# A change to a kernel

A Trainium2 kernel in raw Bass. Each change is traced through the code before it is run; then its result is given, and at the end why.

## The inputs

From the reference program:

~~~python
D_MODEL = 2048
BATCH = 1
SEQ = 256
DEPTH = 1
HEAD_DIM = 64
D_MIX = D_MODEL
N_MIX_HEADS = D_MIX // HEAD_DIM
N_CONV_GROUPS = N_MIX_HEADS // 4
N_FOX_HEADS = (N_MIX_HEADS - N_CONV_GROUPS) // 2
N_NSA_HEADS = N_MIX_HEADS - N_CONV_GROUPS - N_FOX_HEADS
NSA_GROUP = 4
N_NSA_KV = N_NSA_HEADS // NSA_GROUP
D_FOX = N_FOX_HEADS * HEAD_DIM
D_NSA = N_NSA_HEADS * HEAD_DIM
D_NSA_KV = N_NSA_KV * HEAD_DIM
D_CONV = N_CONV_GROUPS * HEAD_DIM
IN_SPLITS = (D_FOX, D_FOX, D_FOX, N_FOX_HEADS,
             D_NSA, D_NSA_KV, D_NSA_KV, D_NSA_KV, D_NSA_KV, D_NSA_KV, D_NSA_KV, 3 * N_NSA_HEADS,
             D_CONV, D_CONV)
D_IN = sum(IN_SPLITS)
D_FF = 4 * D_MODEL
Q_BLOCK = 128
CMP_LEN = 32
CMP_STRIDE = 16
SEL_LEN = 64
N_SEL = 16
WINDOW = 512
CONV_WIDTH = 31
N_BUCKETS = 32
MAX_DISTANCE = 128
EPS = 1e-6
NEG = -1e30
BIG = 1e9
kernel_name = "hybrid_fox_nsa_conformer_adaln_trunk"
_drawn_inputs = setup_inputs
def setup_inputs(seed: int = 0) -> dict:
    key = jax.random.key(seed)
    ks = jax.random.split(key, 24)
    n = jax.random.normal
    f32 = jnp.float32
    L, Dh = CMP_LEN, HEAD_DIM
    return {
        "x": n(ks[0], (BATCH, SEQ, D_MODEL), f32),
        "c": n(ks[1], (BATCH, D_MODEL), f32),
        "w_mod": n(ks[2], (DEPTH, D_MODEL, 6 * D_MODEL), f32) * (0.5 * D_MODEL ** -0.5),
        "b_mod": n(ks[3], (DEPTH, 6 * D_MODEL), f32) * 0.02,
        "norm1_g": 1.0 + 0.05 * n(ks[4], (DEPTH, D_MODEL), f32),
        "w_in": n(ks[5], (DEPTH, D_MODEL, D_IN), f32) * D_MODEL ** -0.5,
        "b_f": jax.random.uniform(ks[6], (DEPTH, N_FOX_HEADS), f32, 3.0, 6.0),
        "w_cmp_k": n(ks[7], (DEPTH, L, Dh, Dh), f32) * (L * Dh) ** -0.5,
        "w_cmp_v": n(ks[8], (DEPTH, L, Dh, Dh), f32) * (L * Dh) ** -0.5,
        "pos_cmp": n(ks[9], (DEPTH, L, Dh), f32) * 0.5,
        "conv_w": n(ks[10], (DEPTH, CONV_WIDTH, D_CONV), f32) * CONV_WIDTH ** -0.5,
        "conv_b": n(ks[11], (DEPTH, D_CONV), f32) * 0.02,
        "conv_ln_g": 1.0 + 0.05 * n(ks[12], (DEPTH, D_CONV), f32),
        "conv_ln_b": n(ks[13], (DEPTH, D_CONV), f32) * 0.02,
        "w_out": n(ks[14], (DEPTH, D_MIX, D_MODEL), f32) * D_MIX ** -0.5,
        "norm2_g": 1.0 + 0.05 * n(ks[15], (DEPTH, D_MODEL), f32),
        "w_mlp1": n(ks[16], (DEPTH, D_MODEL, D_FF), f32) * D_MODEL ** -0.5,
        "w_mlp2": n(ks[17], (DEPTH, D_FF, D_MODEL), f32) * D_FF ** -0.5,
        "rel_bias": n(ks[18], (N_BUCKETS, N_NSA_HEADS), f32) * 0.5,
        "final_g": 1.0 + 0.05 * n(ks[19], (D_MODEL,), f32),
    }
def setup_inputs(seed=0):
    import zlib
    import numpy as np
    out = dict(_drawn_inputs(seed))
    spreads = {}
    factors = {'norm1_g': 6.885,
     'b_f': 4.004,
     'conv_b': 29.718,
     'conv_ln_g': 24.863,
     'conv_ln_b': 62.929,
     'rel_bias': 2.702,
     'norm2_g': 4.973,
     'pos_cmp': 3.029}
    for name, (base, spread) in spreads.items():
        noise = np.random.default_rng([zlib.crc32(name.encode()), seed]).standard_normal(out[name].shape)
        drawn = base * np.exp(spread * noise) if base else spread * noise
        out[name] = __import__('jax').numpy.asarray(drawn.astype(out[name].dtype))
    for name, factor in factors.items():
        out[name] = (out[name] * factor).astype(out[name].dtype)
    return out
~~~

## The kernel

This version passes the check below. Parts that the changes do not touch are left out, as marked.

~~~python
import math
from contextlib import ExitStack
import numpy as np
import concourse.bass as bass
from concourse import mybir
P = 128
D = 2048
S = 256
TT = S // P
KT = D // P
FF = 4 * D
HD = 64
NFOX = 12
NNSA = 12
# ... lines 15 to 22 left out
GW = 512
TAIL = 176
NB = 32
NEG = -1e30
SCALE = 8.0
# ... lines 28 to 35 left out
CA, CG, FV, FE, NQ, NS, NC, FA, FB, FC, TL = range(N_IN)
STRAIGHT = (FV, FE, TL)
OPEN_LONG = {FA: 3, FB: 0, FC: 1, TL: 2}
OPEN_LATE = {CA: 3, CG: 0, FV: 1, FE: 2}
UNITS = [(g, 0, 1, g % 4, True, g not in OPEN_LONG) for g in range(N_IN)]
# ... lines 41 to 45 left out
N_UNITS = len(UNITS)
COPIED = [u for u, (g, q, n, _, _, closed) in enumerate(UNITS) if closed and q + n < 4]
ADDED = [u for u, (g, q, n, _, _, closed) in enumerate(UNITS) if closed and q + n == 4]
BEFORE = [max((w for w in range(u) if UNITS[w][3] == UNITS[u][3]), default=None) for u in range(N_UNITS)]
IN_QUARTERS = [(g, q) for g, first, n, *_ in UNITS for q in range(first, first + n)]
N_IN_Q = len(IN_QUARTERS)
FIRST_HALF = [2 * sum(unit[2] for unit in UNITS[:u]) for u in range(N_UNITS + 1)]
# ... lines 53 to 60 stand in the diff
G_OUT = N_IN
G_MLP = G_OUT + 4
N_GROUPS = G_MLP + 8 * QUARTERS
BPAD = 384
ARENA = 68 * 1024 + 512
AT_XN = 47 * 1024 - 512
# ... lines 67 to 73 left out
FOX_STEPS = NFOX + 1
# ... lines 75 to 83 left out
OUT_END = [last_half(i, range(8)) for i in range(4)]
EARLY_END = [last_half(i, range(3)) for i in range(4)]
# ... lines 86 to 96 left out
AHEAD = 3
# ... lines 98 to 120 left out
def pairs(step):
    first, count, t = (0, NFOX, step) if step < FOX_STEPS else (NFOX, 2 * NNSA, step - FOX_STEPS)
    if t % 2:
        return None, first + t - 1, None
    return first + t if t < count else None, None, first + t - 2 if t else None
MOD_FIRST = 8
# ... lines 127 to 145 stand in the diff
assert LATE_SLOTS + sum(LATE_LOADS.values()) == MOD_G2 - MOD_LATE
FIRST_UP = [(i, j) for j in range(4) for i in (0, 1, 3)] + [(2, j) for j in range(4)]
# ... lines 148 to 150 left out
LATE_SCALE = {6: (8, 2, MOD_LATE + 4), 12: (10, 2, MOD_LATE + 8), 18: (12, 2, MOD_LATE + 12), 24: (14, 2, MOD_G2)}
LATE_H = {13: 4, 17: 5, 21: 6, 26: 7}
HW = GW // 2
SPLIT_HALVES = (1, 3, 5)
N_SPLIT = len(SPLIT_HALVES)
SPLIT_QUARTERS = range(1, QUARTERS - 1)
FIRST_SPLIT = (2, 3)
# ... lines 158 to 161 left out
def split_of(q, cg, j):
    first = FIRST_SPLIT[0] if isinstance(q, int) and q == 0 else 0
    return (cg - first) * N_SPLIT + SPLIT_HALVES.index(j)
def split_count(q, cg, j):
    if isinstance(q, int) and q == 0:
        return split_of(0, cg, j) + 1
# ... lines 168 to 174 stand in the diff
          convw_d, convb_d, lng_d, lnb_d, rel_d, onehot_d, out_d):
    f32, f32r = mybir.dt.float32, mybir.dt.float32r
    ALU, ACT, AX = mybir.AluOpType, mybir.ActivationFunctionType, mybir.AxisListType
    bias_scratch = nc.dram_tensor("bias_scratch", (NNSA, BPAD), f32, kind="Internal").ap()
    x2_scratch = nc.dram_tensor("x2_scratch", (P, TT * D), f32, kind="Internal").ap()
    ctx = ExitStack()
    with ctx:
        def sb(name, shape, dt=f32, where=ctx):
            return where.enter_context(nc.sbuf_tensor(name, shape, dt))
        def sem(name):
            return ctx.enter_context(nc.semaphore(name))
        raw = [sb(f"raw{i}", [P, 4 * GW]) for i in range(4)]
# ... lines 187 to 198 left out
        m_sum = sb("m_sum", [P, 4 * KT])
# ... lines 200 to 205 left out
        n1 = sb("n1", [P, KT])
        n2 = sb("n2", [P, KT])
        scale_h = sb("scale_h", [P, KT])
        ssq = sb("ssq", [P, 3, TT, 4])
# ... lines 210 to 223 left out
        rel_t = sb("rel_t", [NB, NNSA])
# ... lines 225 to 239 left out
        K = 1024
        act_both = in_hold("act", 0, [P, KT, 2, S], f32r)
        act_hi, act_lo = act_both[:, :, 0, :], act_both[:, :, 1, :]
# ... lines 243 to 250 left out
        x_a = at("x_a", 0, [P, TT, D])
        sq_a = at("sq_a", 16 * K, [P, D])
        onehot = at("onehot", 24 * K, [NB, S])
        bias_p = at("bias_p", 25 * K, [NNSA, BPAD])
        xn_t = at("xn_t", AT_XN, [P, KT, S])
        h_f = [at(f"h_f{i}", AT_XN + 16 * K + 2 * K * i, [P, 2 * S]) for i in range(2)]
# ... lines 257 to 315 left out
        quad = [ctx.enter_context(nc.psum_tensor(f"quad{i}", [P, 4 * GW], f32)) for i in range(2)]
        pair = [quad[i // 2][:, i % 2 * 2 * GW:(i % 2 + 1) * 2 * GW] for i in range(4)]
        aux = [pair[2 + i // 2][:, i % 2 * GW:(i % 2 + 1) * GW] for i in range(4)]
        head_bank, o_bank, spare = aux[0:2], aux[2], aux[3]
        c_in = sem("c_in")
        col_in = sem("col_in")
        rel_in = sem("rel_in")
        c_ps = sem("c_ps")
        early_full = [sem(f"early_full{i}") for i in range(2)]
        c_row = sem("c_row")
        first_in = [sem(f"first_in{i}") for i in range(MOD_FIRST)]
        small_in = sem("small_in")
        x_in = [sem(f"x_in{i}") for i in range(TT)]
        consts = sem("consts")
        raw_full = [sem(f"raw_full{i}") for i in range(4)]
        mod_full = [sem(f"mod_full{i}") for i in range(2)]
        late_full = [sem(f"late_full{i}") for i in range(4)]
        hi_done = sem("hi_done")
        lo_done = sem("lo_done")
        pe_half = sem("pe_half")
        evac_act = sem("evac_act")
# ... lines 337 to 339 left out
        mod_step = sem("mod_step")
# ... lines 341 to 344 left out
        act_sq = sem("act_sq")
# ... lines 346 to 358 left out
        xn_ok = sem("xn_ok")
# ... lines 360 to 365 left out
        xt_ps = sem("xt_ps")
        xt_ok = sem("xt_ok")
        col_ok = sem("col_ok")
        h_ok = sem("h_ok")
        h_ready = sem("h_ready")
# ... lines 371 to 375 left out
        bias_ps = sem("bias_ps")
        bias_row = sem("bias_row")
# ... lines 378 to 421 left out
        h_hi = sem("h_hi")
# ... lines 423 to 447 left out
        t_step = sem("t_step")
        t_made = sem("t_made")
# ... lines 450 to 455 stand in the diff
            return tensor[(j // 2) % 4][:, (j % 2) * 2 * width:(j % 2 + 1) * 2 * width]
        def results_of(g, bank):
# ... lines 458 to 472 left out
        def mod_buffer(m):
            slot = MOD_SLOT[m]
# ... lines 475 to 477 left out
        def late_buffer(j):
            slot, uses = j % LATE_SLOTS, j // LATE_SLOTS + 1
# ... lines 480 to 492 left out
        def _(sp):
            def weights(g, q):
                sp.wait_ge(lo_done, (g - 1) * 8 + 2 * q + 2)
                sp.dma_start(raw[q][:, :], main_d[g * 4 + q, :, :]).then_inc(raw_full[q], 16)
            def modulation(m, slot):
                sp.wait_ge(mod_step, m)
                sp.dma_start(mod_raw[slot][:, :], wmod_d[m, :, :]).then_inc(mod_full[slot], 16)
            def late_modulation(j):
                if j >= LATE_SLOTS:
                    sp.wait_ge(mod_step, MOD_LATE + j - LATE_SLOTS + 2)
                dst, full, _ = late_buffer(j)
                sp.dma_start(dst[:, :], wmod_d[MOD_LATE + j, :, :]).then_inc(full, 16)
            sp.dma_start(c_col[:, :], c_d).then_inc(c_in, 16)
            def first_modulation(m):
# ... lines 507 to 533 stand in the diff
                         (convb[:, :], convb_d), (lng[:, :], lng_d), (lnb[:, :], lnb_d),
                         (pos_t[:, :], pos_d)]
                assert len(loads) == N_SMALL
# ... lines 537 to 556 stand in the diff
                    m += 1
                if turn == SMALL_TURN:
                    small_loads()
                if turn == X2_TURN:
                    sp.wait_ge(mt_ps, 6)
                    for tt in range(TT):
                        sp.dma_start(x2[:, tt, 0:2 * GW], x_d[tt * P:(tt + 1) * P, 0:2 * GW]).then_inc(x2_in, 16)
                    late_modulation(3)
                if turn == NSA_TURN + 12:
                    sp.wait_ge(pe_half, max(EARLY_END[2:] + [last_half(i, range(3)) for i in range(2)]))
# ... lines 567 to 609 left out
        def _(pool):
# ... lines 611 to 634 left out
            nc.gpsimd.memset(bias_p[:, :], NEG).then_inc(consts, 1)
            def compressed_zeros():
                pool.wait_ge(pe_half, IN_HALVES)
                pool.wait_ge(mt_ps, 3)
                for dst, value in ((k_cmp[:, :, :], 0.0), (v_cmp_t[:, :, :], 0.0), (v_cmp[:, :, :], 0.0),
                                   (s_cmp[:, :, :, :], NEG), (p_cmp[:, :, :, 16:32], 0.0)):
                    nc.gpsimd.memset(dst, value).then_inc(zeros, 1)
            def shared_zeros():
                pool.wait_ge(x2_saved, 16)
                pool.wait_ge(xn_ok, 2 * TT + 1)
                pool.wait_ge(xn_act, 1)
                pool.wait_ge(raw_ps, len(RAW_B))
                nc.gpsimd.memset(shared[:, :, :], 0.0).then_inc(shared_zero, 1)
            def tap_sums():
# ... lines 649 to 671 left out
        def _(act):
# ... lines 673 to 679 left out
            def first_squares(tt):
                act.wait_ge(x_in[tt], 16)
                for cg in range(4):
                    n = 4 * tt + cg
                    A(sq_a[:, n * GW // 2:(n + 1) * GW // 2].bitcast(mybir.dt.bfloat16),
                      x_a[:, tt, cg * GW:(cg + 1) * GW], ACT.Square, accum_out=ssq[:, 0, tt, cg:cg + 1])\
                        .then_inc(act_sq, 1)
            first_squares(0)
            for n in range(2):
# ... lines 689 to 712 stand in the diff
                act.wait_ge(pe_half, g * 8 + j - 3)
                A(w_hi[j % 4][:, HW:4 * HW], block_half(raw, j, GW)[:, HW:4 * HW], ACT.Copy).then_inc(hi_done, 1)
            def combined_hi(q, i, j):
                n = split_of(q, i - 4, j)
                act.wait_ge(t_made, split_count(q, i - 4, j))
                A(t_hi[n % 2][:, :], t_sum[n % 2][:, :], ACT.Copy).then_inc(t_cast, 1)
            def sums_hi(q, i):
                act.wait_ge(s_made, q * N_SPLIT + (i + 1))
# ... lines 721 to 731 stand in the diff
                act.wait_ge(h_ok, 2 * b + 2)
                A(act_hi[:, 2 * b:2 * b + 2, :], h_f[b % 2][:, :].rearrange("p (k t) -> p k t", k=2), ACT.Copy)\
                    .then_inc(h_hi, 1)
# ... lines 735 to 741 stand in the diff
                act.wait_ge(pe_half, UNIT_END[u])
                for dst, src in results_of(UNITS[u][0], pair[UNITS[u][3]]):
                    last = A(dst, src, ACT.Copy)
                last.then_inc(evac_act, 1)
            def conv_products(tap):
                if tap in DMA_TAPS:
# ... lines 748 to 751 left out
                    for ct in range(CT):
                        last = A((conv_q if n else conv_b)[:, ct, :], conv_in[:, ct, tap:tap + S], ACT.Copy,
                                 scale=convw[:, ct, tap:tap + 1])
                    last.then_inc(tap_part, 1)
                if tap in SCALAR_TAPS:
                    i = SCALAR_TAPS.index(tap)
                    act.wait_ge(conv_sem, CHAIN_TAPS.index(SCALAR_TAPS[i - 2]) + 1 if i > 2 else 1)
                    for ct in range(CT):
                        dst = conv_y[:, ct, :] if tap == 0 else conv_p[i % 2][:, ct, :]
# ... lines 761 to 780 stand in the diff
                    last = A(score[a % 2][:, at:at + n], score[a % 2][:, at:at + n], ACT.Exp, scale=-1.0,
                             bias=neg_max[:, 2 * a + tt:2 * a + tt + 1],
                             accum_out=row_sum[:, 2 * a + tt:2 * a + tt + 1])
                last.then_inc(p_ready, 1)
            def copy_transposes(a):
# ... lines 786 to 788 left out
                A(prob_t[a % 2][:, :], head_bank[a % 2][:, 0:3 * P], ACT.Copy).then_inc(t_act, 1)
            def mix_hi(n):
                act.wait_ge(mt_ps, n + 1)
                dst = fox_hi[:, 2 * n:2 * n + 2, :] if n < 3 else nsa_hi[:, 2 * n - 6:2 * n - 4, :]
# ... lines 793 to 796 left out
            def squares(n, cg, sums, junk):
                act.wait_ge(x2_sum, sums)
                for tt in range(TT):
                    A(junk[tt][:, cg * GW:(cg + 1) * GW], x2[:, tt, cg * GW:(cg + 1) * GW], ACT.Square,
                      accum_out=ssq[:, n, tt, cg:cg + 1]).then_inc(act_sq, 1)
            junk = [xn2[:, tt, :] for tt in range(TT)]
            def last_squares(tt):
# ... lines 804 to 807 left out
                cols = slice(3 * GW, 4 * GW)
                A(junk[tt][:, cols], x2[:, tt, cols], ACT.Square, accum_out=ssq[:, 1, tt, 3:4]).then_inc(pass_sq, 1)
                act.wait_ge(dve_ms, 2 + tt)
# ... lines 811 to 817 stand in the diff
                for k in range(2):
                    A(h2_f[0][:, k * S + tt * P:k * S + (tt + 1) * P], aux[0][:, k * S + tt * P:k * S + (tt + 1) * P],
# ... lines 820 to 829 stand in the diff
                            act.wait_ge(bias_out, 16)
                        copy_result(u)
                if turn == TAP_HALF - 1:
# ... lines 833 to 838 stand in the diff
                    weight_hi_in(half)
# ... lines 840 to 929 left out
            def scale_shift2(b, source):
                if b >= 2:
                    act.wait_ge(h2_ready, b - 1)
                for k in (2 * b, 2 * b + 1):
                    A(h2_f[b % 2][:, (k % 2) * S:(k % 2 + 1) * S], source[:, (k % 2) * S:(k % 2 + 1) * S],
                      ACT.Identity, bias=m_sum[:, 2 * KT + 2 * k:2 * KT + 2 * k + 1],
                      scale=scale_h[:, k:k + 1]).then_inc(h_ok, 1)
                if b >= 2:
                    act.wait_ge(h_ok, KT + 2 * b + 2)
                    A(act_hi[:, 2 * b:2 * b + 2, :], h2_f[b % 2][:, :].rearrange("p (k t) -> p k t", k=2), ACT.Copy)\
                        .then_inc(h_hi, 1)
            def normalized(b):
                if b in RAW_B:
                    act.wait_ge(raw_used, b)
                    scale_shift2(b, x_r[b])
                else:
                    act.wait_ge(xt_ps, KT // 2 + b - KT // 4 + 1)
                    A(late_tile(b), aux[b % 2][:, :], ACT.Copy).then_inc(late_ok, 1)
            def first_relu(i):
                if i:
                    act.wait_ge(u_ready, i)
                A(relu[:, :], pair[UP_PAIR[i]][:, :], ACT.Relu).then_inc(up_used, 1)
            def copy_rest(q, i):
                act.wait_ge(u_ready, q * 4 + i)
                banks = quad[i % 2][:, :].rearrange("p (m h t) -> p m h t", m=4, h=2)
                A(relu[:, :].rearrange("p (k t) -> p k t", k=4), banks[:, :, 1, :], ACT.Copy).then_inc(up_copy, 1)
            def cast_up(q, i):
                act.wait_ge(up_square, q * 4 + (i - 3))
                A(u_hi[:, 4 * i:4 * i + 4, :], relu[:, :].rearrange("p (k t) -> p k t", k=4), ACT.Copy)\
                    .then_inc(u_cast, 1)
            normalized(1)
            for n in range(4, 8 * HALVES):
# ... lines 962 to 968 stand in the diff
                    if n == relu_half(i):
                        act.wait_ge(pe_half, G_MLP * 8 + 28 + i + 1)
                        first_relu(i)
                    if n == relu_half(i) + 1 and i < N_SPLIT:
                        act.wait_ge(u_step, 2 * i + 1)
                        A(u_keep[i][:, :], relu[:, GW:2 * GW], ACT.Copy).then_inc(u_kept, 1)
# ... lines 975 to 1030 left out
        def _(pe):
# ... lines 1032 to 1120 left out
            def last_down_group():
                g = N_GROUPS - 1
                for tt in range(TT):
                    for n, j in enumerate(END_ORDER):
                        if tt == 0:
                            pe.wait_ge(u_ready, (QUARTERS - 1) * 4 + (j // 2 + 1))
                            pe.wait_ge(lo_done, g * 8 + (n + 1))
                        weights = (w_hi[j], w_lo[j]) if j < 4 else (end_hi[j - 4], end_lo[j - 4])
                        for kk in range(2):
                            k = 2 * j + kk
                            last = token_rows(3, j, k, kk, u_hi, u_lo, n == kk == 0, n == 7 and kk == 1, tiles=[tt],
                                              weights=weights)
                    last.then_inc(end_tile, 1)
# ... lines 1134 to 1145 stand in the diff
                    begin = opened and j == kk == 0
                    end = closed and j == 2 * nq - 1 and kk == 1
                    if g in STRAIGHT:
                        last = token_rows(at, n, k, kk, act_hi, act_lo, begin, end, TAIL if g == TL else GW)
                    else:
                        last = feature_rows(at, n, k, kk, begin, end)
                last.then_inc(pe_half, 1)
            def split_rows():
                for cg in range(4):
                    cols = slice(cg * GW, (cg + 1) * GW)
                    mm(aux[cg][:, :], ones_r[:, :], acc_hi[:, cols], start=True, stop=False)
                    last = mm(aux[cg][:, :], ones_r[:, :], acc_lo[:, cols], start=False, stop=True)
                last.then_inc(pe_mod, 1)
            pe.wait_ge(pool_c, 2)
            pe.wait_ge(mod_step, 1)
            for k in range(KT):
                one = mm(quad[0][:, k * P:(k + 1) * P], c_act[:, k:k + 1].to_broadcast([P, P]), ident[:, :],
# ... lines 1163 to 1182 stand in the diff
                if i >= 2 and j == 0:
                    pe.wait_ge(evac_add, added((NC, TL)[i - 2]))
                elif i < 2 and j == 0:
                    pe.wait_ge(early_ok, i + 1)
                elif i == 2 and j == 6:
                    pe.wait_ge(t_act, NFOX + 2 * NNSA)
# ... lines 1189 to 1197 left out
                for kk in range(2):
                    begin = kk == 0 and (j == 0 or i >= 2 and j == 6)
                    end = kk == 1 and n + 1 in (OUT_END[i], EARLY_END[i] if i >= 2 else None)
# ... lines 1201 to 1322 left out
            for slot, (half, step) in enumerate(SLOTS):
                if step is not None:
# ... lines 1325 to 1328 left out
                    if scored is not None:
                        scores(scored)
# ... lines 1331 to 1344 stand in the diff
                    pe.wait_ge(f_sb, 1)
                    mix_transposes(0)
                if slot == MIX_SLOTS[1]:
                    pe.wait_ge(mix_ready, 1)
                    mix_transposes(1)
                if slot == MIX_SLOTS[2]:
# ... lines 1351 to 1411 left out
                if slot == NSA_SLOT + 22:
                    pe.wait_ge(gate_row, 4)
                    compressed_outputs(2)
                if slot == MIX_SLOTS[5]:
# ... lines 1416 to 1422 stand in the diff
                    elif half == LAST_OUT:
                        for tt in range(TT):
                            for n in range(LAST_OUT - BY_TILE + 1, LAST_OUT + 1):
                                if tt and n == LAST_OUT:
                                    first_transposes(0)
                                half_out(n, [tt])
            def normalized(b):
                pe.wait_ge(xn_ok, 2 * TT + 1)
                pe.wait_ge(xn_act, 1)
                if b == KT // 4:
                    pe.wait_ge(h_ok, KT + 2)
                elif b == KT // 4 + 1:
                    pe.wait_ge(raw_used, 1)
# ... lines 1436 to 1442 left out
                last.then_inc(xt_ps, 1)
            def first_half():
                pe.wait_ge(first_hi, 2 * TT)
                pe.wait_ge(lo_done, G_MLP * 8 + 1)
                for k in range(2):
                    for m in range(4):
                        out = pair[UP_PAIR[0]][:, m * S:(m + 1) * S]
                        cols = slice(k * GW + m * P, k * GW + (m + 1) * P)
                        mm(out, w_hi[0][:, cols], act_hi[:, k, :], start=k == 0 and m % 2 == 0, stop=False,
                           skip_group_check=True)
# ... lines 1453 to 1518 left out
        def _(dve):
# ... lines 1520 to 1525 left out
                dve.wait_ge(dve_c, chain[0])
            def weight_lo(g, j, width=GW, last=None):
# ... lines 1528 to 1535 stand in the diff
                v.tensor_tensor_reduce(out=src[:, :], in0=src[:, :], in1=acc[0][:, :], scale=1.0, scalar=0.0,
                                       op0=ALU.mult, op1=ALU.add, accum_out=m_col[:, col:col + 1])\
                    .then_inc(mod_step, 1)
            def modulation_row(m, k, gate, src, full, arrivals, first=False):
# ... lines 1540 to 1542 left out
                dve.wait_ge(mod_step, m + 1)
                out = acc[1 - gate][:, :]
                STT(out, src[:, :], c_act[:, bass.ds(k, 1)], out, ALU.mult, ALU.add).then_inc(mod_step, 1)
# ... lines 1546 to 1551 left out
            def scale_shift(first, count, done, gain, at):
                dve.wait_ge(mod_step, done + 1)
                cols = slice(2 * first, 2 * (first + count))
                link(TTn(m_sum[:, cols], m_col[:, cols], b_col[:, cols], ALU.add))
                STT(scale_h[:, at:at + count], view(m_sum[:, cols], [[2, count]], 1), 1.0, gain[:, at:at + count],
                    ALU.add, ALU.mult).then_inc(col_ok, 1)
            def inverse_rms(n):
                dve.wait_ge(act_sq, 4 * TT * (n + 1))
                link(v.tensor_reduce(newton[:, :], ssq[:, n, :, :], AX.X, ALU.add))
                TS(mean_sq[:, :], newton[:, :], 1.0 / D, EPS, ALU.mult, ALU.add).then_inc(dve_ms, 1)
# ... lines 1562 to 1565 left out
                link(TS(newton[:, :], newton[:, :], -0.5, 1.5, ALU.mult, ALU.add))
# ... lines 1567 to 1575 stand in the diff
            def weight_lo_in(n):
# ... lines 1577 to 1605 stand in the diff
                if tap < 0:
# ... lines 1607 to 1609 left out
                elif tap == CONV_W:
# ... lines 1611 to 1613 left out
                elif tap in VECTOR_TAPS:
                    dve.wait_ge(conv_sem, CHAIN_TAPS.index(tap))
# ... lines 1616 to 1761 left out
            def gated(bank3, row, cols, done):
                gate3 = view(row[:, cols], [[0, TT], [1, GW]])
                if done:
                    dve.wait_ge(x2_sum, done)
# ... lines 1766 to 1775 stand in the diff
                if step is not None:
# ... lines 1777 to 2161 left out
def kernel(x, c, w_mod, b_mod, norm1_g, w_in, b_f, w_cmp_k, w_cmp_v, pos_cmp, conv_w, conv_b, conv_ln_g,
# ... lines 2163 to 2184 left out
    w1, w2 = np.asarray(w_mlp1)[0], np.asarray(w_mlp2)[0]
# ... lines 2186 to 2193 stand in the diff
    stream += [first_up.reshape(16, P, 4 * GW)]
    for q in range(QUARTERS):
        down = blocks(w2[q * D:(q + 1) * D]).reshape(4, 4, P, 2, 4, HW)
        for cg in FIRST_SPLIT if q == 0 else range(4) if q in SPLIT_QUARTERS else ():
# ... lines 2198 to 2237 left out
~~~

## The check

Each version is built for the chip and then run in the instruction-level simulator with its race detector on. The run must end, and the outputs must be finite and agree with the reference within bounds. A version can fail by a data race, a semaphore race, a deadlock, NaN or inf, wrong values, a read of memory that it has not written, or a refusal by the build. The simulator fills memory that was never written with NaN and refuses most reads of bytes that still belong to an earlier tile. The race detector takes semaphore waits and drains, with what follows from them, as order. Queue order serves between TensorE's matmuls and transposes, except in the row-tile case below; on another engine it does not order a compute instruction's write after an earlier compute instruction's read, whatever the distance. It also counts as data races, when nothing orders them, two engines on one PSUM bank and 32-partition quadrant, reads included; two matmuls from different row tiles of one tiling mode into one bank and quadrant; and two Pool instructions in which different Q7 cores both read or both write the same 16 partitions, the cores being counted from each operand's start partition. A wait on an engine's compute instruction covers its earlier compute instructions. Most reads of SBUF or PSUM bytes last written under another tensor's name are refused, padding included.

## Change 1, to the kernel above

~~~diff
--- before.py
+++ after.py
@@ -53,8 +53,9 @@
 HALF_AT = [(u, j) for u, unit in enumerate(UNITS) for j in range(2 * unit[2])]
 IN_HALVES = 2 * N_IN_Q
 FIRST_GROUPS = 4
-HALF_AT[0:8] = [(n % 4, n // 4) for n in range(8)]
-UNIT_END = [5 + u if u < 4 else FIRST_HALF[u + 1] for u in range(N_UNITS)]
+FIRST_HALVES = 2 * FIRST_GROUPS
+HALF_AT[0:FIRST_HALVES] = [(2 * (n % 2), n // 2) for n in range(FIRST_HALVES)]
+UNIT_END = [FIRST_HALVES - 1 + u // 2 if u < FIRST_GROUPS else FIRST_HALF[u + 1] for u in range(N_UNITS)]
 assert N_IN_Q == 4 * N_IN
 def added(g):
     return 1 + [UNITS[u][0] for u in ADDED].index(g)
@@ -127,19 +128,23 @@
 MOD_G1 = 2 * KT
 MOD_H2 = 3 * KT
 MOD_G2 = 5 * KT
-MODS_AT = {turn: 1 + (turn in (9, 21, 27, 33)) for turn in range(5, 60, 2) if turn != 45}
+MODS_AT = {turn: 1 for turn in (9, 10, 12, 13, 15, 16, 18, 20, 21, 23, 24, 26, 27, 29, 30, 32, 33, 35, 36, 38, 39, 41, 42, 44)}
+MODS_AT |= {turn: 1 for turn in range(47, 60, 2)}
 MODS_AT |= {FOX_AT + AHEAD + t: 1 for t in (1, 3, 5, 6, 7, 9, 11)}
 MODS_AT |= {NSA_TURN + t: 1 for t in (0, 1, 4, 7, 9, 13, 14, 15, 17, 18, 19, 20, 21, 23)}
 MODS_AT |= {NSA_TURN + t: 2 for t in (5, 11)}
 MOD_LATE = 64
-MOD_SLOT = {m: m % 4 for m in range(8, 20)} | {m: (m - 20) % 3 for m in range(20, 28)}
-MOD_SLOT |= {m: m % 2 for m in range(28, MOD_LATE + 2)}
+MOD_SLOT = {m: m % 4 for m in range(8, 24)} | {m: (m - 24) % 3 for m in range(24, 32)}
+MOD_SLOT |= {m: m % 2 for m in range(32, MOD_LATE + 2)}
+SLOT_LAST = {b: max(m for m in MOD_SLOT if MOD_SLOT[m] == slot) for b, slot in ((4, 3), (6, 2))}
 MOD_USES = {m: sum(MOD_SLOT[n] == MOD_SLOT[m] for n in range(MOD_FIRST, m + 1)) for m in MOD_SLOT}
 MOD_NEXT = {m: next((n for n in MOD_SLOT if n > m and MOD_SLOT[n] == MOD_SLOT[m]), None) for m in MOD_SLOT}
 SMALL_TURN = 44
 LATE_AHEAD = 1
 LATE_MODS = (4, 5, 6, 7, 9, 11, 12, 14, 15, 17, 18, 20, 21, 23, 24)
 LATE_SLOTS = 6
+X_SLOT = 9
+X_TURN = X_SLOT + AHEAD
 LATE_LOADS = {3: 2, 4: 1, 5: 1, 7: 1, 9: 1, 11: 1, 12: 1, 14: 1, 15: 1}
 assert MOD_FIRST + sum(MODS_AT.values()) == MOD_LATE
 assert MOD_LATE + LATE_AHEAD + len(LATE_MODS) == MOD_G2
@@ -168,7 +173,7 @@
     return q * 4 * N_SPLIT + (split_of(q, cg, j) + 1 - (4 - len(FIRST_SPLIT)) * N_SPLIT)
 def relu_half(i):
     return 32 + 2 * i
-H_AT = {12: 2, 20: 3, 27: 4, 33: 5, 39: 6, 45: 7}
+H_AT = {15: 2, 22: 3, 34: 4, 36: 5, 43: 6, 46: 7}
 def view(ap, dims, shift=0):
     return bass.AP(ap.tensor, ap.offset + shift, [list(ap.ap[0])] + [list(d) for d in dims])
 def build(nc, x_d, c_d, wmod_d, bcol_d, bmod_d, n1_d, n2_d, fg_d, main_d, tail_d, bf_d, wck_d, wcv_d, pos_d,
@@ -450,6 +455,8 @@
         t_cast = sem("t_cast")
         t_done = sem("t_done")
         N_SMALL = 7
+        def pair_ready(b):
+            return b + 1 + min(b + 1, 2)
         def half_end(q, i, j):
             return (q * 8 + (G_MLP + i)) * 8 + (j + 1)
         def block_half(tensor, j, width):
@@ -507,27 +514,20 @@
                 sp.dma_start(first_raw[m][:, :], wmod_d[m, :, :]).then_inc(first_in[m], 16)
             for tt in range(TT):
                 sp.dma_start(x_a[:, tt, :], x_d[tt * P:(tt + 1) * P, :]).then_inc(x_in[tt], 16)
-                first_modulation(tt)
+            sp.dma_start(rel_t[:, :], rel_d).then_inc(rel_in, 16)
+            sp.dma_start(onehot[:, :], onehot_d).then_inc(rel_in, 16)
             sp.dma_start(n1[:, :], n1_d).then_inc(col_in, 16)
             sp.dma_start(b_col[:, :], bcol_d).then_inc(col_in, 16)
             def early_modulation(m, steps):
                 sp.wait_ge(mod_step, steps)
                 dst, full, _ = mod_buffer(m)
                 sp.dma_start(dst[:, :], wmod_d[m, :, :]).then_inc(full, 16)
-            def first_block(n):
-                sp.dma_start(raw[n][:, :], main_d[n, :, :]).then_inc(raw_full[n], 16)
-            for m in range(2, 4):
-                first_modulation(m)
-            sp.dma_start(rel_t[:, :], rel_d).then_inc(rel_in, 16)
-            sp.dma_start(onehot[:, :], onehot_d).then_inc(rel_in, 16)
-            first_block(0)
-            first_block(1)
-            for m in range(4, 7):
-                first_modulation(m)
-            sp.wait_ge(mod_step, 4)
-            first_modulation(7)
-            first_block(2)
-            first_block(3)
+            for k in range(4):
+                for m in (2 * k, 2 * k + 1):
+                    if m == MOD_FIRST - 1:
+                        sp.wait_ge(mod_step, 4)
+                    first_modulation(m)
+                sp.dma_start(raw[k][:, :], main_d[k, :, :]).then_inc(raw_full[k], 16)
             def small_loads():
                 loads = [(n2[:, :], n2_d),
                          (bf_b[:, :], bf_d.to_broadcast([P, NFOX])), (convw[:, :, :], convw_d),
@@ -537,20 +537,22 @@
                 for dst, src in loads:
                     sp.dma_start(dst, src).then_inc(small_in, 16)
             def next_quarter(r):
-                sp.wait_ge(lo_done, 2 * (r - 4) + 2)
+                sp.wait_ge(pe_half if r < 8 else lo_done, 2 * (r - 4) + 2)
                 g, q = IN_QUARTERS[r] if r < N_IN_Q else (None, None)
                 if g == TL:
                     sp.dma_start(raw[r % 4][:, 0:4 * TAIL], tail_d[q, :, :]).then_inc(raw_full[r % 4], 16)
                 else:
                     sp.dma_start(raw[r % 4][:, :], main_d[r, :, :]).then_inc(raw_full[r % 4], 16)
-            for n in range(2):
-                early_modulation(MOD_FIRST + n, n + 2)
             m = MOD_FIRST
             for turn, (half, _) in enumerate(TURNS):
                 if half is not None and half % 2:
                     next_quarter(half // 2 + 4)
-                if turn in (1, 3):
-                    early_modulation(10 + turn // 2, 8 - turn // 2)
+                if turn == 1:
+                    early_modulation(MOD_FIRST, 2)
+                    early_modulation(MOD_FIRST + 1, 3)
+                if turn == 3:
+                    early_modulation(MOD_FIRST + 2, 8)
+                    early_modulation(MOD_FIRST + 3, 7)
                 for _ in range(MODS_AT.get(turn, 0)):
                     if MOD_NEXT[m] is not None:
                         early_modulation(MOD_NEXT[m], m + 2)
@@ -689,24 +691,25 @@
                 act.wait_ge(c_ps, n + 1)
                 cols = slice(n * (D // 2), (n + 1) * (D // 2))
                 A(acc[0][:, cols], quad[0][:, cols], ACT.Copy).then_inc(c_row, 1)
-            first_squares(1)
             act.wait_ge(dve_ms, 1)
             A(root[:, :], mean_sq[:, :], ACT.Sqrt).then_inc(act_root, 1)
-            def scale_x(half):
+            def scale_x(c):
                 act.wait_ge(rstd_ok, 1)
-                cols = slice(half * (D // 2), (half + 1) * (D // 2))
+                cols = slice(c * GW, (c + 1) * GW)
                 for tt in range(TT):
                     A(x_a[:, tt, cols], x_a[:, tt, cols], ACT.Copy, scale=rstd[:, tt:tt + 1]).then_inc(xn_ok, 1)
-            def copy_x(b):
-                act.wait_ge(xt_ps, b + 1)
-                A(xn_t[:, 2 * b:2 * b + 2, :], aux[b % 2][:, :].rearrange("p (k t) -> p k t", k=2),
+            def copy_x(c):
+                act.wait_ge(xt_ps, c + 1)
+                A(xn_t[:, 4 * c:4 * c + 4, :], pair[2 + c % 2][:, :].rearrange("p (k t) -> p k t", k=4),
                   ACT.Copy).then_inc(xt_ok, 1)
             def weight_hi(g, j, width=GW, end=False):
                 act.wait_ge(raw_full[j // 2], (g + 1) * 16)
                 dst = end_hi[j - 4] if end else w_hi[j % 4]
-                if not end and not (isinstance(g, int) and g == 0 and j < 4):
+                if not end:
                     act.wait_ge(pe_half, g * 8 + j - 3)
-                A(dst[:, 0:2 * width], block_half(raw, j, width), ACT.Copy).then_inc(hi_done, 1)
+                first = isinstance(g, int) and g * 8 + j == FIRST_HALVES
+                A(dst[:, 0:2 * width], block_half(raw, j, width), ACT.Copy)\
+                    .then_inc(hi_done, 1 + FIRST_HALVES if first else 1)
             def split_hi(q, i, j):
                 g = q * 8 + (G_MLP + i)
                 act.wait_ge(raw_full[j // 2], (g + 1) * 16)
@@ -721,11 +724,20 @@
                 A(s_hi[i][:, :], s_sum[i][:, :], ACT.Copy).then_inc(s_cast, 1)
             def weight_hi_in(n):
                 weight_hi(n // 8, n % 8, TAIL if n < IN_HALVES and UNITS[HALF_AT[n][0]][0] == TL else GW)
+            def scale_first(k):
+                act.wait_ge(col_ok, k + 1)
+                h = h_f[k // 2][:, (k % 2) * S:(k % 2 + 1) * S]
+                A(h, xn_t[:, k, :], ACT.Identity, bias=m_sum[:, 2 * k:2 * k + 1], scale=scale_h[:, k:k + 1])\
+                    .then_inc(h_ok, 1)
+                act.wait_ge(h_ok, k + 1)
+                A(act_hi[:, k, :], h, ACT.Copy).then_inc(h_hi, 1)
             def scale_shift(b):
-                act.wait_ge(col_ok, b + 1)
-                act.wait_ge(xt_ok, b + 1)
-                if b >= 2:
-                    act.wait_ge(h_ready, b - 1)
+                act.wait_ge(col_ok, pair_ready(b))
+                act.wait_ge(xt_ok, b // 2 + 1)
+                act.wait_ge(h_ready, pair_ready(b - 2))
+                act.wait_ge(pe_half, FIRST_HALVES)
+                if b in SLOT_LAST:
+                    act.wait_ge(mod_step, SLOT_LAST[b] + 2)
                 for k in (2 * b, 2 * b + 1):
                     A(h_f[b % 2][:, (k % 2) * S:(k % 2 + 1) * S], xn_t[:, k, :], ACT.Identity,
                       bias=m_sum[:, 2 * k:2 * k + 1], scale=scale_h[:, k:k + 1]).then_inc(h_ok, 1)
@@ -735,7 +747,7 @@
             def bias_rows():
                 act.wait_ge(consts, 1)
                 act.wait_ge(bias_ps, 1)
-                A(bias_p[:, P - 1:P - 1 + S], aux[3][0:NNSA, 0:S], ACT.Copy, scale=SCALE).then_inc(bias_row, 1)
+                A(bias_p[:, P - 1:P - 1 + S], quad[0][0:NNSA, 0:S], ACT.Copy, scale=SCALE).then_inc(bias_row, 1)
                 act.wait_ge(bias_row, 1)
                 act.dma_start(bias_scratch[:, :], bias_p[:, :]).then_inc(bias_out, 16)
             def copy_result(u):
@@ -761,20 +773,17 @@
                         last = A(dst, conv_in[:, ct, tap:tap + S], ACT.Copy if tap else ACT.Identity,
                                  scale=convw[:, ct, tap:tap + 1], bias=0.0 if tap else convb[:, ct:ct + 1])
                     last.then_inc(conv_tap, 1)
+            bias_rows()
             scale_x(0)
+            scale_x(1)
             copy_x(0)
             copy_x(1)
-            weight_hi_in(0)
-            scale_shift(0)
-            weight_hi_in(1)
-            weight_hi_in(2)
-            copy_x(2)
-            copy_x(3)
-            scale_x(1)
-            weight_hi_in(3)
-            for b in range(4, KT // 2):
-                copy_x(b)
-            bias_rows()
+            act.wait_ge(xt_ok, 1)
+            scale_first(0)
+            scale_x(2)
+            scale_x(3)
+            for k in range(1, 4):
+                scale_first(k)
             def exp_scores(a):
                 act.wait_ge(s_biased, a + 1)
                 for tt, (at, n) in enumerate(((0, P), (P, S))):
@@ -811,7 +820,7 @@
                 A(root[:, tt:tt + 1], mean_sq[:, tt:tt + 1], ACT.Sqrt).then_inc(act_root, 1)
             def first_rows(tt):
                 act.wait_ge(b0_ps, tt + 1)
-                act.wait_ge(col_ok, KT // 2 + 1)
+                act.wait_ge(col_ok, KT // 2 + 2 + 1)
                 for k in range(2):
                     A(act_hi[:, k, tt * P:(tt + 1) * P], aux[0][:, k * S + tt * P:k * S + (tt + 1) * P], ACT.Identity,
                       bias=m_sum[:, 2 * KT + 2 * k:2 * KT + 2 * k + 1], scale=scale_h[:, k:k + 1]).then_inc(first_hi, 1)
@@ -820,10 +829,8 @@
                       ACT.Identity, bias=m_sum[:, 2 * KT + 2 * k:2 * KT + 2 * k + 1], scale=scale_h[:, k:k + 1])\
                         .then_inc(h_ok if tt else first_hf, 1)
             for turn, (half, step) in enumerate(TURNS):
-                if turn < FIRST_GROUPS:
+                if turn < FIRST_HALVES:
                     continue
-                if turn == FIRST_GROUPS + 1:
-                    scale_shift(1)
                 for u in COPIED:
                     if turn == UNIT_END[u] + 3:
                         if u == COPIED[0]:
@@ -833,6 +840,9 @@
                     act.wait_ge(small_in, 16 * N_SMALL)
                     act.wait_ge(evac_add, added(CG))
                     A(conv_y[:, :, :], conv_y[:, :, :], ACT.Sigmoid).then_inc(conv_sig, 1)
+                if turn == X_TURN:
+                    copy_x(2)
+                    copy_x(3)
                 if turn in H_AT:
                     scale_shift(H_AT[turn])
                 if half is not None:
@@ -962,7 +972,7 @@
                 if 4 <= n < 10:
                     normalized(n - 2)
                 if n in LATE_H:
-                    act.wait_ge(col_ok, KT // 2 + LATE_H[n] - 2)
+                    act.wait_ge(col_ok, KT // 2 + 2 + LATE_H[n] - 2)
                     act.wait_ge(late_ok, LATE_H[n] - KT // 4 + 1)
                     scale_shift2(LATE_H[n], late_tile(LATE_H[n]))
                 for i in range(4):
@@ -1134,12 +1144,14 @@
             def half_in(n):
                 u, j = HALF_AT[n]
                 g, q0, nq, at, opened, closed = UNITS[u]
+                if j == 0 and u in (6, 7):
+                    pe.wait_ge(xt_ok, u - 3)
                 if j == 0 and opened and BEFORE[u] is not None:
                     if BEFORE[u] in COPIED:
                         pe.wait_ge(evac_act, COPIED.index(BEFORE[u]) + 1)
                     else:
                         pe.wait_ge(evac_add, ADDED.index(BEFORE[u]) + 1)
-                pe.wait_ge(h_ready, 2 * q0 + j + 1)
+                pe.wait_ge(h_ready, pair_ready(2 * q0 + j))
                 pe.wait_ge(lo_done, n + 1)
                 for kk in range(2):
                     k = 4 * q0 + 2 * j + kk
@@ -1163,20 +1175,44 @@
                          start=True, stop=True)
                 if k % (KT // 2) == KT // 2 - 1:
                     one.then_inc(c_ps, 1)
-            def x_transposes(b):
-                pe.wait_ge(xn_ok, TT if b < KT // 4 else 2 * TT)
-                if b >= 2:
-                    pe.wait_ge(xt_ok, b - 1)
-                for kk in range(2):
+            def x_transposes(c):
+                pe.wait_ge(xn_ok, TT * (c + 1))
+                if c >= 2:
+                    pe.wait_ge(evac_act, COPIED.index(c) + 1)
+                for kk in range(4):
                     for tt in range(TT):
-                        k = 2 * b + kk
-                        last = nc.tensor.transpose(aux[b % 2][:, kk * S + tt * P:kk * S + (tt + 1) * P],
+                        k = 4 * c + kk
+                        last = nc.tensor.transpose(pair[2 + c % 2][:, kk * S + tt * P:kk * S + (tt + 1) * P],
                                                    x_a[:, tt, k * P:(k + 1) * P], ident[:, :])
                 last.then_inc(xt_ps, 1)
+            def first_sweep(n):
+                k = n // 2
+                pe.wait_ge(raw_full[k], 16)
+                pe.wait_ge(h_ok, k + 1)
+                if n == 0:
+                    pe.wait_ge(bias_row, 1)
+                if n == 1:
+                    pe.wait_ge(xt_ok, 2)
+                h = h_f[k // 2][:, (k % 2) * S:(k % 2 + 1) * S]
+                half = block_half(raw, n, GW)
+                for i in range(2):
+                    g = 2 * (n % 2) + i
+                    weights = half[:, i * GW:(i + 1) * GW]
+                    if g in STRAIGHT:
+                        for tt in range(TT):
+                            last = mm(pair[g][:, tt * GW:(tt + 1) * GW], h[:, tt * P:(tt + 1) * P], weights,
+                                      start=k == 0, stop=k == 3, skip_group_check=True)
+                    else:
+                        for m in range(4):
+                            last = mm(pair[g][:, m * S:(m + 1) * S], weights[:, m * P:(m + 1) * P], h,
+                                      start=k == 0 and m % 2 == 0, stop=k == 3, skip_group_check=True)
+                last.then_inc(pe_half, 1)
             pe.wait_ge(consts, 1)
             pe.wait_ge(c_row, 2)
-            for b in range(KT // 4):
-                x_transposes(b)
+            pe.wait_ge(rel_in, 2 * 16)
+            mm(quad[0][0:NNSA, 0:S], rel_t[:, :], onehot[:, :], start=True, stop=True).then_inc(bias_ps, 1)
+            for c in range(2):
+                x_transposes(c)
             def half_out(n, tiles=range(TT)):
                 i, j = OUT_ITEMS[n - IN_HALVES]
                 at = EARLY_PAIR[i] if i >= 2 and j < 3 else OUT_PAIR[i]
@@ -1331,14 +1367,9 @@
                     if transposed is not None:
                         transposes(transposed)
                         transposes(transposed + 1)
-                if slot == 2:
-                    for b in range(KT // 4, KT // 2):
-                        x_transposes(b)
-                    pe.wait_ge(rel_in, 2 * 16)
-                    mm(spare[0:NNSA, 0:S], rel_t[:, :], onehot[:, :], start=True, stop=True).then_inc(bias_ps, 1)
-                    pe.wait_ge(xt_ok, KT // 2)
-                if slot == 3:
-                    pe.wait_ge(bias_row, 1)
+                if slot == X_SLOT:
+                    for c in range(2, 4):
+                        x_transposes(c)
                 if slot == F_SLOT:
                     forget_sums()
                 if slot == MIX_SLOTS[0]:
@@ -1416,7 +1447,9 @@
                     pe.wait_ge(mix_mul, 6)
                     mix_transposes(5)
                 if half is not None:
-                    if half < IN_HALVES:
+                    if half < FIRST_HALVES:
+                        first_sweep(half)
+                    elif half < IN_HALVES:
                         half_in(half)
                     elif half <= LAST_OUT - BY_TILE:
                         half_out(half)
@@ -1528,8 +1561,9 @@
                 dve.wait_ge(hi_done, g * 8 + ((j if last is None else last) + 1))
                 end = last is not None and j >= 4
                 hi, lo = (end_hi[j - 4], end_lo[j - 4]) if end else (w_hi[j % 4], w_lo[j % 4])
+                first = isinstance(g, int) and g * 8 + j == FIRST_HALVES
                 TTn(lo[:, 0:2 * width], block_half(raw, j, width), hi[:, 0:2 * width].bitcast(f32), ALU.subtract)\
-                    .then_inc(lo_done, 1)
+                    .then_inc(lo_done, 1 + FIRST_HALVES if first else 1)
             def modulation_column(m, src, full, arrivals):
                 dve.wait_ge(full, arrivals)
                 col = m if m < MOD_G1 else m - KT
@@ -1567,9 +1601,12 @@
                 TTn(rstd[:, :], rstd[:, :], newton[:, :], ALU.mult).then_inc(rstd_ok, 1)
             dve.wait_ge(c_sig, 1)
             TTn(c_act[:, :], c_tmp[:, :], c_col[:, :], ALU.mult).then_inc(mod_step, 1)
-            dve.wait_ge(c_row, 2)
+            def split_first(k):
+                dve.wait_ge(h_hi, k + 1)
+                TTn(act_lo[:, k, :], h_f[k // 2][:, (k % 2) * S:(k % 2 + 1) * S], act_hi[:, k, :].bitcast(f32),
+                    ALU.subtract).then_inc(h_ready, 1)
             def split_h(b):
-                dve.wait_ge(h_hi, b + 1)
+                dve.wait_ge(h_hi, pair_ready(b))
                 src = h_f[b % 2][:, :].rearrange("p (k t) -> p k t", k=2)
                 TTn(act_lo[:, 2 * b:2 * b + 2, :], src, act_hi[:, 2 * b:2 * b + 2, :].bitcast(f32),
                     ALU.subtract).then_inc(h_ready, 1)
@@ -1577,29 +1614,29 @@
                 weight_lo(n // 8, n % 8, TAIL if n < IN_HALVES and UNITS[HALF_AT[n][0]][0] == TL else GW)
             def first_modulation(m):
                 modulation_column(m, first_raw[m], first_in[m], 16)
-            first_modulation(0)
-            first_modulation(1)
+            dve.wait_ge(x_in[1], 16)
+            for cg in range(4):
+                x_part = x_a[:, 1, cg * GW:(cg + 1) * GW]
+                junk = sq_a[:, (4 + cg) * GW // 2:(5 + cg) * GW // 2].bitcast(mybir.dt.bfloat16)
+                v.tensor_tensor_reduce(out=junk, in0=x_part, in1=x_part, scale=1.0, scalar=0.0, op0=ALU.mult, op1=ALU.add, accum_out=ssq[:, 0, 1, cg:cg + 1])\
+                    .then_inc(act_sq, 1)
             inverse_rms(0)
-            first_modulation(2)
-            first_modulation(3)
-            dve.wait_ge(col_in, 2 * 16)
-            scale_shift(0, 2, 4, n1, 0)
-            weight_lo_in(0)
-            split_h(0)
-            weight_lo_in(1)
-            weight_lo_in(2)
-            first_modulation(4)
-            weight_lo_in(3)
-            for m in range(5, MOD_FIRST):
-                first_modulation(m)
-            scale_shift(2, 2, MOD_FIRST, n1, 2)
+            dve.wait_ge(c_row, 2)
+            for k in range(4):
+                first_modulation(2 * k)
+                first_modulation(2 * k + 1)
+                if k == 0:
+                    dve.wait_ge(col_in, 2 * 16)
+                scale_shift(k, 1, 2 * k + 2, n1, k)
+            for k in range(4):
+                split_first(k)
             def split_h2(b):
                 dve.wait_ge(h_ok, KT + 2 * b + 2)
                 src = h2_f[b % 2][:, :].rearrange("p (k t) -> p k t", k=2)
                 if b < 2:
                     link(v.tensor_copy(act_hi[:, 2 * b:2 * b + 2, :], src))
                 else:
-                    dve.wait_ge(h_hi, KT // 2 + b - 1)
+                    dve.wait_ge(h_hi, KT // 2 + 2 + b - 1)
                 TTn(act_lo[:, 2 * b:2 * b + 2, :], src, act_hi[:, 2 * b:2 * b + 2, :].bitcast(f32),
                     ALU.subtract).then_inc(h2_ready, 1)
             def add_tap(tap):
@@ -1766,10 +1803,8 @@
                 TTn(upd3, bank3, gate3, ALU.mult).then_inc(evac_dve, 1)
             m = MOD_FIRST
             for turn, (half, step) in enumerate(TURNS):
-                if turn < FIRST_GROUPS:
+                if turn < FIRST_HALVES:
                     continue
-                if turn == FIRST_GROUPS + 1:
-                    split_h(1)
                 if turn == 8:
                     dve.wait_ge(bias_out, 16)
                     link(v.memset(conv_in[:, :, 0:CONV_W - 1], 0.0))
@@ -2186,8 +2221,7 @@
     w_o = blocks(np.asarray(w_out)[0]).reshape(16, P, 2, 2 * GW).transpose(0, 2, 1, 3).reshape(32, P, 2 * GW)
     w_o = w_o[[8 * i + j for i, j in OUT_ITEMS]].reshape(16, 2, P, 2 * GW).transpose(0, 2, 1, 3).reshape(16, P, 4 * GW)
     w_i = np.stack([quarters[g][q] for g, q in IN_QUARTERS])
-    w_i[:4] = w_i[:4].reshape(4, P, 2, 2 * GW).transpose(2, 0, 1, 3).reshape(4, 2, P, 2 * GW).transpose(0, 2, 1, 3)\
-        .reshape(4, P, 4 * GW)
+    w_i[:4] = w_i[:4].reshape(4, P, 4, GW).transpose(2, 1, 0, 3).reshape(4, P, 4 * GW)
     stream = [w_i, w_o]
     first_up = blocks(w1[:, :D]).reshape(16, P, 2, 2 * GW).transpose(0, 2, 1, 3).reshape(32, P, 2 * GW)
     first_up = first_up[[8 * i + j for i, j in FIRST_UP]].reshape(16, 2, P, 2 * GW).transpose(0, 2, 1, 3)
~~~

### Trace

1. Hunks in order, without judgement.
- `HALF_AT`/`UNIT_END`: eight first halves, each covering two groups and one k tile.
- `MODS_AT`, `MOD_SLOT`, `SLOT_LAST`, `X_SLOT`, `X_TURN`, `H_AT`: new schedule.
- `pair_ready`: new counting for `h_ready`, `h_hi`, `col_ok`.
- SP: load order, and `next_quarter` waits on `pe_half` for r < 8.
- ACT: `scale_x`/`copy_x` work on 512-column chunks; `scale_first`; `bias_rows` reads `quad[0]`; `hi_done` jumps by 9 at half 8.
- ACT late: two `col_ok` waits gain 2.
- PE: `half_in` waits, `x_transposes(c)` with four k tiles, `first_sweep`, bias matmul moved.
- DVE: squares of x for token tile 1, `split_first`, `lo_done` jump, `split_h2` count.
- Host: `w_i[:4]` repacked as k, P, g, GW.

2. Does the repacking match `first_sweep`? `transpose(2, 1, 0, 3)` puts k tile k of groups 0 to 3 in `raw[k]`. `block_half(raw, n, GW)` takes `raw[n // 2]`, half n % 2, so i selects group 2*(n % 2)+i. n=0 gives k=0, groups 0,1; n=5 gives k=2, groups 2,3; n=7 gives k=3, groups 2,3. Groups 0,1 end at `pe_half` 7 and groups 2,3 at 8, as `UNIT_END` says.

3. Do the accumulation flags hold? For groups 0,1, m=0 and m=2 start the two banks of `pair[g]`; m=1 and m=3 find clear bits and overwrite, since `first_mm` clears the whole bank in the written quadrants, as the Trainium skill's PSUM page states. Groups 2,3 use a whole bank per tt. Both operands are fp32 in SBUF. Each group's bank pair is its own.

4. Who used those banks before? `quad[0]` held the broadcast c and then the bias rows; PE waits `c_row` 2 before the bias matmul, and n=0 waits `bias_row` 1. `pair[2]` and `pair[3]` held transposes 0 and 1; n=1 waits `xt_ok` 2. These waits close the reuse.

5. Does the start stall? ACT does `first_squares(0)`, the c rows, then waits `dve_ms`. DVE waits `x_in[1]`, adds four increments to `act_sq`, and `inverse_rms(0)` waits 8. That needs all four from ACT and all four from DVE; later ACT squares come after `dve_ms`, so no other increment can stand in. DVE then waits `c_row` 2, which needs only PE and ACT. SP's `wait_ge(mod_step, 4)` needs c_act plus modulations 0 to 2, already loaded. No cycle at the start. The junk for cg=3 ends at 8*256 = 2048, the width of `sq_a`. Its bf16 output has an fp32 `accum_out`; no printed line shows a builder check that refuses it.

6. Raw reuse: r=4 waits `pe_half` 2, r=5 waits 4, r=7 waits 8, each after both sweeps of that buffer. r=8 waits `lo_done` 10. Half 8 adds 9 and half 9 adds 1, giving 10, so it covers both readers of `raw[0]`. DVE at half 8 waits `hi_done` 9, reached by ACT's jump. The Trainium skill gives compute increments as 1; whether the builder takes 9 is not shown, so this stays a small open risk.

7. Pair counts: `pair_ready(0)=2`, `pair_ready(1)=4`, `pair_ready(2)=5`, `pair_ready(7)=10`. `scale_shift(2)` waits `h_ready` 2, both readers of `h_f[0]`, and `pe_half` 8, the sweeps' reads. Late waits on `col_ok` and `h_hi` gained 2 to match two extra increments. `h_ok` still totals 16. Waits on these semaphores in omitted lines cannot be judged.

8. Second transposes: slot 9 waits `evac_act` for units 2 and 3. ACT issues those copies at turns 10 and 11, needing `pe_half` 8; weights for turns 10 and 11 need 7 and 8. `copy_x(2)` and `copy_x(3)` follow at turn 12. Units 6 and 7 wait `xt_ok` 3 and 4. No cycle here.

9. The diff adds corrections for semaphores that count more. Which one counts less? Before, `x_transposes(b)` ran for b=0..7, each ending in `last.then_inc(xt_ps, 1)`: total 8. Now it runs for c=0,1 before the loop and c=2,3 at slot 9, one increment each: total 4. `copy_x` matches with `act.wait_ge(xt_ps, c + 1)`.

10. Who else waits on `xt_ps`? ACT's late `normalized(b)`, in no hunk, has `act.wait_ge(xt_ps, KT // 2 + b - KT // 4 + 1)`, which is b+5. `if 4 <= n < 10: normalized(n - 2)` brings b=4 at n=6, when b is outside `RAW_B`: the wait is for 9. b=7 waits for 12.

11. Can other increments make up the four? PE's late `normalized(b)` ends in `last.then_inc(xt_ps, 1)`; its special cases are b = `KT // 4` = 4 and 5, so it serves 4 to 7. In the passing version 8+1 = 9 matched b=4 exactly. Raw-side blocks have their own `raw_ps`, which Pool waits on. Now normalized(4) makes 5, and even all four reach only 8. ACT waits for 9 forever.

12. Does the block reach the end of the kernel? ACT is in order, so `late_ok`, later `weight_hi` and the relu copies never follow; DVE and PE then starve. `xt_ok` fell from 8 to 4 too, but its printed waits were rewritten.

13. Ranking: the `xt_ps` shortage is certain on every schedule. Earlier reuse of PSUM, `raw` and `h_f` is closed by printed waits. The increment of 9 and the bf16 junk output are lesser, unproven refusals. The forecast is a deadlock, with ACT waiting at `normalized(4)`.

Verdict before the run: it deadlocks (chance of passing: 4 in 100).

### Result

The version failed with a data race.

~~~text
RaceCondition: Single-core race (core 0)
READ(xn2_97) without proper synchronization with prior op WRITE(xn2_97) which is DVE instruction #593, but this READ is only synchronized with DVE instructions through #592.
Prior Instruction I-10761 : DVE TensorScalarPtr out=[dt.float32@xn2_97_set+1024:[[4096, 128], [1, 1024]]] in=[dt.float32@x2_96_set+1024:[[4096, 128], [1, 1024]], dt.float32@rstd_set:[[2, 128], [1, 1]]] op0=AluOpType.mult reverse0=False op1=AluOpType.bypass reverse1=False apply_transpose=False is_tensor_scalar_addr=False is_scalar_tensor_tensor=False is_tensor_tensor_scan=False negate_second_output=False  update:S[xn_ok]++1
Current Instruction I-5857 :  PE Matmult wait:S[h_ok]>=18 out=[dt.float32@quad1_set:[[2048, 128], [1, 128]]] in=[dt.float32@ident_set:[[128, 128], [1, 128]], dt.float32@xn2_97_set+1024:[[4096, 128], [1, 128]]] start_tensor_calc=True stop_tensor_calc=True is_transpose=True tile_size=(128, 128) tile_position=(0, 0) 
~~~

## Trying a fix

PE's transpose reads `xn2` before DVE instruction #593 has written it. That write adds one to `xn_ok`; `h_ok` 18 is the reader's `KT + 2` wait in `normalized(4)`. Formerly `scale_x` ran twice with TT increments: four, so `2 * TT + 1` = 5 counted the DVE write. The new `scale_x(c)` runs four times: eight, so 5 passes on the early x chunks. The repair asks for `4 * TT + 1` = 9, in PE's `normalized` and in Pool's `shared_zeros`, which has the same slip. Restoring wide chunks would undo the change. The opposite slip, from steps 9 to 11, also needs mending: `x_transposes` now gives `xt_ps` four increments, not eight, so ACT's late wait needs base `KT // 4`.

~~~diff
--- before.py
+++ after.py
@@ -644,5 +644,5 @@
             def shared_zeros():
                 pool.wait_ge(x2_saved, 16)
-                pool.wait_ge(xn_ok, 2 * TT + 1)
+                pool.wait_ge(xn_ok, 4 * TT + 1)
                 pool.wait_ge(xn_act, 1)
                 pool.wait_ge(raw_ps, len(RAW_B))
@@ -954,5 +954,5 @@
                     scale_shift2(b, x_r[b])
                 else:
-                    act.wait_ge(xt_ps, KT // 2 + b - KT // 4 + 1)
+                    act.wait_ge(xt_ps, b + 1)
                     A(late_tile(b), aux[b % 2][:, :], ACT.Copy).then_inc(late_ok, 1)
             def first_relu(i):
@@ -1461,5 +1461,5 @@
                                 half_out(n, [tt])
             def normalized(b):
-                pe.wait_ge(xn_ok, 2 * TT + 1)
+                pe.wait_ge(xn_ok, 4 * TT + 1)
                 pe.wait_ge(xn_act, 1)
                 if b == KT // 4:
~~~

With eight early increments, 9 is reached only through the late DVE write, for PE and Pool alike. ACT's wait becomes 5 for b=4 and 8 for b=7, matching four early and four late transposes, so the deadlock behind the race should go too. The main risk is a wait on `xn_ok`, `xt_ps`, `xt_ok`, `h_ready` or `h_hi` in left-out lines that still uses an old total. The printed counts agree, so a pass is likelier than not. Chance of passing: 80 in 100.

The patched version passed the check.

The message shows only that nothing orders PE's read after DVE's write, not that the read came first, as the try puts it. The pass shows that the three new counts work together; no run tested the Pool or ACT hunk alone, and the patched version was not run on a chip. Raising the PE threshold cures the fault: the wait again needs DVE's increment. That 9 comes only with DVE's write supposes no other `xn_ok` increment in left-out lines. The split into chunks is kept.

## Why change 1 failed

A wait proves that a producer has finished only if the other increments cannot reach its value without it; increments ordered after the wait, or after those that it counts, do no harm. Before the change, the early increments stopped one short of the threshold. For `xt_ps` the converse holds: a threshold above all that can arrive never clears. A chip could be harmed (not run): engines synchronize only through semaphores, the Trainium skill's architecture overview states.

The trace in hindsight. No step recounted `xn_ok`. Step 9 asked "Which one counts less?" and followed `xt_ps`, so the semaphore that counts more went unchecked. Step 11 used PE's `normalized` but not its first line, `pe.wait_ge(xn_ok, 2 * TT + 1)`. Comparing 4 × TT = 8 with 5 would have shown the race.

The `xt_ps` arithmetic of steps 9 to 11 agrees with the printed lines: ACT would wait for 9 with at most 8 available. The patched version waits for `b + 1`, which is 5 at b = 4, though no run showed that deadlock by itself. Step 13 wrongly ranked it first: the PE transposes feeding that wait already read `xn2` unordered. Its claim of closed reuse names only PSUM, `raw` and `h_f`; `xn2` was left out.

Step 8 also erred: `UNIT_END` is 8 for units 2 and 3, so both copies fall at turn 11, not 10 and 11; its conclusion stands. The refusals feared in steps 5 and 6 did not occur, since the kernel built and ran. Step 5 also says that `c_row` 2 "needs only PE and ACT", but PE first waits for `pool_c` 2 and for `mod_step` 1, which DVE has given by then; the patched run ended, so no cycle follows.

To carry over. When a change splits a loop into more calls that each increment a semaphore, or merges it into fewer, list every later wait on that semaphore on every engine and recompute its threshold. Too many early increments can release a wait too soon, just as too few hang it.
